# A change to a kernel

A Trainium2 kernel in raw Bass. Each change is traced through the code before it is run; then its result is given, and at the end why.

## The inputs

From the reference program:

~~~python
D_MODEL = 2048
BATCH = 1
SEQ = 256
DEPTH = 1
HEAD_DIM = 128
MIX_WIDTH = D_MODEL
A_HEADS = MIX_WIDTH // (2 * HEAD_DIM)
B_HEADS = MIX_WIDTH // (2 * HEAD_DIM)
A_WIDTH = A_HEADS * HEAD_DIM
B_WIDTH = B_HEADS * HEAD_DIM
DIFF_DIM = HEAD_DIM // 2
IN_WIDTH = 3 * A_WIDTH + 3 * B_WIDTH
DILATED_CONFIGS = ((128, 1), (512, 4), (2048, 16))
ROPE_THETA = 500000.0
ROPE_FRACTION = 4
D_FF = ((-(-8 * D_MODEL // 3) + 255) // 256) * 256
Q_BLOCK = 128
RMS_EPS = 1e-6
SUBLN_EPS = 1e-5
NEG_INF = -1e30
FOX_HEADS = 8
FOX_HD = 128
FOX_WIDTH = FOX_HEADS * FOX_HD
MLSTM_HEADS = 4
MLSTM_DQK = 128
MLSTM_DV = 256
MLSTM_QK_WIDTH = MLSTM_HEADS * MLSTM_DQK
MLSTM_V_WIDTH = MLSTM_HEADS * MLSTM_DV
MLSTM_CHUNK = 64
D_FF_2 = 5632
CONV_W = 3
EPS = 1e-6
OFF_FQ = 0
OFF_FK = OFF_FQ + FOX_WIDTH
OFF_FV = OFF_FK + FOX_WIDTH
OFF_FF = OFF_FV + FOX_WIDTH
OFF_MQ = OFF_FF + FOX_HEADS
OFF_MK = OFF_MQ + MLSTM_QK_WIDTH
OFF_MV = OFF_MK + MLSTM_QK_WIDTH
OFF_MO = OFF_MV + MLSTM_V_WIDTH
def setup_inputs(seed=0):
    out = dict(first_inputs(seed))
    for name, value in second_inputs(seed + 1).items():
        if name != "x":
            out[name + "_2"] = value
    return out
def setup_inputs(seed=0):
    import zlib
    import numpy as np
    out = dict(_drawn_inputs(seed))
    spreads = {}
    factors = {'lambda_qk': 8.0,
     'subln': 3.917,
     'norm_ffn': 3.302,
     'q_norm_g_2': 4.08,
     'k_norm_g_2': 3.201,
     'm_i_bias_2': 64.0,
     'conv_b_2': 4.135}
    for name, (base, spread) in spreads.items():
        noise = np.random.default_rng([zlib.crc32(name.encode()), seed]).standard_normal(out[name].shape)
        drawn = base * np.exp(spread * noise) if base else spread * noise
        out[name] = __import__('jax').numpy.asarray(drawn.astype(out[name].dtype))
    for name, factor in factors.items():
        out[name] = (out[name] * factor).astype(out[name].dtype)
    return out
~~~

## The kernel

This version passes the check below. Parts that the changes do not touch are left out, as marked.

~~~python
from contextlib import ExitStack
import math
import concourse.bass as bass
from concourse import mybir
F32 = mybir.dt.float32
F32R = mybir.dt.float32r
ALU = mybir.AluOpType
ACT = mybir.ActivationFunctionType
X = mybir.AxisListType.X
P = 128
D = 2048
S = 256
NT = S // P
KT = D // P
HEADS = 8
M_HEADS = 4
M_DV = 256
HALF = HEADS * P
# ... lines 19 to 24 left out
UK = 2
EARLY = 4
W = 512
NS = 4
WH = 384
C3 = 3 * HALF
# ... lines 31 to 36 left out
NG = HEADS + 2 * M_HEADS
# ... lines 38 to 40 left out
CONV_T = 2 * FF // P
def plan():
    phases, unit, by_act, by_dve = {}, 0, 0, 0
# ... lines 44 to 46 left out
        unit, by_act, by_dve = unit + units, by_act + act, by_dve + dve
    def ffn(name, by):
        for t, width in enumerate(THIRDS):
# ... lines 50 to 66 left out
PH = plan()
# ... lines 68 to 75 left out
START_BANKS = (4, 5, 6, 7, 2, 3, 4, 5)
FREE = 3
def at(i, c, step):
    return c if i is None else i * step + c
class Head:
    def __init__(self, i, first, per):
        self.i, self.first, self.per = i, first, per
# ... lines 83 to 112 left out
def two_blocks(nc, a, out):
    ctx = ExitStack()
    with ctx:
        def sb(name, shape, dt=F32):
            return ctx.enter_context(nc.sbuf_tensor(name, [P, *shape], dt))
        def sem(name):
            return ctx.enter_context(nc.semaphore(name))
# ... lines 120 to 122 left out
        raw = [sb(f"raw{j}", [UK, W]) for j in range(NS)]
# ... lines 124 to 147 left out
        junk = sb("junk", [W])
        neg_max, top = sb("neg_max", [NT, 2]), sb("top", [NT])
        den, rden = sb("den", [2, NT]), sb("rden", [2, NT])
        coef, floor = sb("coef", [NT]), sb("floor", [NT])
        head_ss, head_ms, head_rstd = sb("head_ss", [4]), sb("head_ms", [4]), sb("head_rstd", [4])
# ... lines 153 to 158 stand in the diff
        gz, lf, f_sum = sb("gz", [NT, NG]), sb("lf", [NT, NG]), sb("f_sum", [NT, NG])
        gt, a_gate = sb("gt", [NT, NG]), sb("a_gate", [NT, M_HEADS])
        gates_T = y[0:2 * NG, 0, :]
        h_norm = prob[:, 2 * S:4 * S].rearrange("p (t n) -> p t n", t=NT)
        ps = [ctx.enter_context(nc.psum_tensor(f"ps{j}", [P, W], F32)) for j in range(8)]
        pair = (ps[0:2], ps[2:4])
# ... lines 165 to 174 left out
        gain_final_bc = z2f[:, 8 * S:8 * S + D]
        fresh = [z2f[:, 2 * D + g * NT * W:2 * D + (g + 1) * NT * W].rearrange("p (t n) -> p t n", t=NT) for g in range(2)]
        merged = z1f[:, 0:NT * D].rearrange("p (t n) -> p t n", t=NT)
        gm_buf = z1f[:, NT * D:NT * (D + W)].rearrange("p (t n) -> p t n", t=NT)
        ga_buf = [[z2[:, 0, 0:W], z2[:, 1, 0:W]], [z2[:, 0, HALF:HALF + W], z2[:, 0, 2 * HALF:2 * HALF + W]],
                  [z1f[:, NT * (D + W):][:, t * W:(t + 1) * W] for t in range(NT)], [gm_buf[:, t, :] for t in range(NT)]]
# ... lines 181 to 184 left out
        sq_out0, sq_out1 = (v[:, D:3 * D].rearrange("p (t n) -> p t n", t=NT) for v in (z2f, z1f))
        raw_landed = [sem(f"raw_landed{j}") for j in range(NS)]
        hi_ready, lo_ready = sem("hi_ready"), sem("lo_ready")
        slot_used = sem("slot_used")
        by_act, by_dve = sem("evac_by_act"), sem("evac_by_dve")
        x_landed = [sem(f"x_landed{j}") for j in range(4)]
        rows_landed, ident_landed = sem("rows_landed"), sem("ident_landed")
        small_landed, late_landed, gate_w_landed, final_landed = sem("small_landed"), sem("late_landed"), sem("gate_w_landed"), sem("final_landed")
        const_set = sem("const_set")
        rows_T, gain_ready, gain_step = sem("rows_T"), sem("gain_ready"), sem("gain_step")
        kt_T, kt_hi, kt_lo = sem("kt_T"), sem("kt_hi"), sem("kt_lo")
        x_sq, part_sq, ss_ready = sem("x_sq"), sem("part_sq"), sem("ss_ready")
        ms_ready, rstd_ready, norm1_step = sem("ms_ready"), sem("rstd_ready"), sem("norm1_step")
        x_kept, fresh_ready = sem("x_kept"), sem("fresh_ready")
        lam_step, lam_exp, lam_ready = sem("lam_step"), sem("lam_exp"), sem("lam_ready")
        tok_u_T = [sem("tok_gate_T"), sem("tok_up_T")]
        ffn_scale, tok_tanh_ready, tok_T, tok_hi, tok_lo = (sem(n) for n in (
            "ffn_scale", "tok_tanh_ready", "tok_T", "tok_hi", "tok_lo"))
        tanh_ready, silu_step, act_hi, act_lo = sem("tanh_ready"), sem("silu_step"), sem("act_hi"), sem("act_lo")
        conv_start, conv_step = sem("conv_start"), sem("conv_step")
        gate_hi, gate_lo = sem("gate_hi"), sem("gate_lo")
        gates_done, gates_evac, gates_step, gates_act, log_f = (sem(n) for n in (
            "gates_done", "gates_evac", "gates_step", "gates_act", "log_f"))
        cum_done, cum_read, decay_ready = sem("cum_done"), sem("cum_read"), sem("decay_ready")
# ... lines 209 to 215 stand in the diff
        hf = HeadSems(sem, "fox", ("rope", "row_max", "coef", "mixed"))
        block = ctx.enter_context(nc.Block())
        ds = bass.ds
        def rows(w, k0=0, k1=None):
            r = w[k0:w.shape[0] if k1 is None else k1].rearrange("(u k p) n -> u p k n", k=UK, p=P)
            return [r[j] for j in range(r.shape[0])]
        def nothing(u):
            pass
        def done(early, units, g):
            return 2 * EARLY + (g + 1) * (units - EARLY) - 1 if early else (g + 1) * units - 1
        def multiplied(name, i, units, step):
            return slot_used, at(i, NS + PH[name][0] + units, step)
        def evac_free(sem_, name, col, i, g):
            return sem_, at(i, FREE + PH[name][col] + 2 * g - 2, 4)
        BY_ACT, BY_DVE = 1, 2
        SUMMED = {base: PH[name][BY_DVE] for base, name in ((KT, "out_a"), (2 * KT, "ffn1_down2"), (4 * KT, "out2"))}
        CAUSAL_COLS = ((0, 0, P), (1, P, S))
        @block.sync
        def _(sp):
            sp.dma_start(gain_rows[0:KT, 0, :], a["norm_attn"][0].rearrange("(k c) -> k c", c=P)).then_inc(rows_landed, 16)
            sp.dma_start(ident[:], a["c_ident"]).then_inc(ident_landed, 16)
            x_in = a["x"][0].rearrange("(t p) n -> p t n", p=P)
            def load_x(j):
                cols = slice(j * 2 * P, (j + 1) * 2 * P)
                if j >= 4:
                    sp.wait_ge(x_landed[j % 4], 16 * (j // 4))
                sp.dma_start(x[:, :, cols], x_in[:, :, cols]).then_inc(x_landed[j % 4], 16)
            load_x(0)
            def load(n, i, step, src, width):
                sp.wait_ge(lo_ready, at(i, n + 1, step))
                sp.dma_start(raw[n % NS][:, :, 0:width], src).then_inc(raw_landed[n % NS], 16)
            def heads_turn(name, i, c0, behind=None):
                cols = a["w_in"][0][:, c0:c0 + C3].rearrange("(u k p) (c n) -> u k p c n", k=UK, p=P, c=3)
                n = PH[name][0]
# ... lines 250 to 259 stand in the diff
            def stream(name, loops, parts):
                step = sum(len(units) for units, _, _ in parts)
                with sp.Fori(0, loops) as i:
                    n = PH[name][0]
                    for units, col, width in parts:
                        c = col(i)
                        for u in units:
                            src = u[:, :, ds(c, width)]
                            load(n, i, step, src, width)
                            n += 1
            def last_third(name, units):
                step = 2 * len(units)
                order = [(g, u) for us in (range(EARLY), range(EARLY, len(units))) for g in range(2) for u in us]
                for p, (g, u) in enumerate(order):
                    load(PH[name][0] + p, 0, step, units[u][:, :, g * W:(g + 1) * W], W)
                for p in range(step):
                    c = 2 * W + p // len(units) * W
                    load(PH[name][0] + p, 1, step, units[p % len(units)][:, :, c:c + W], W)
            def pairs(name, loops, units, c0, width):
                stream(name, loops, [(units, lambda i, g=g: i * (2 * width) + (c0 + g * width), width) for g in range(2)])
            w_in, w_out, w_in2 = a["w_in"][0], a["w_out"][0], a["w_in_2"][0]
# ... lines 281 to 289 left out
            for dst, src in late:
                sp.dma_start(dst, src).then_inc(late_landed, 16)
            with sp.Fori(0, 4) as i:
                heads_turn("in_a", i, 0)
            for i in range(2):
                for j in range(8):
                    n = PH["out_b"][0] + j
                    src, c = rows(w_out, HALF, D)[j % 4], (2 * i + j // 4) * W
                    if n < N_SPLIT and i == 0:
                        sp.wait_ge(lo_ready, n + 1)
                        for k in range(UK):
                            sp.dma_start(raw[n % NS][:, k, :], src[:, k, c:c + W]).then_inc(raw_landed[n % NS], 16)
# ... lines 302 to 304 left out
            with nc.allow_non_contiguous_dma("a few gate columns"):
                for c, off, n in ((0, OFF_GATES_F, HEADS), (HEADS, OFF_GATES_IF, 2 * M_HEADS)):
                    sp.dma_start(gate_w[:, :, c:c + n], w_in2[:, off:off + n].rearrange("(k p) n -> p k n", p=P))\
# ... lines 308 to 319 left out
            sp.dma_start(gain_final_bc, a["norm_final"].partition_broadcast(P)).then_inc(final_landed, 16)
            pairs("in_m", 3, rows(w_in2), OFF_M, W)
            pairs("in_f", 4, rows(w_in2), 0, WH)
            stream("gate_m", 4, [(rows(w_in2), lambda i: i * W + OFF_GM, W),
                                 (rows(a["w_proj_m_2"][0]), lambda i: (i + 1) * W - W, W)])
            pairs("gate_a", 2, rows(w_in2), OFF_GA, W)
            pairs("proj_a", 2, rows(a["w_proj_a_2"][0]), 0, W)
            pairs("out2", 2, rows(a["w_out_2"][0]), 0, W)
            ffn("ffn2", a["w_up_2"][0], a["w_up_2"][0], FF, a["w_down_2"][0])
# ... lines 329 to 349 stand in the diff
                if also:
                    pe.wait_ge(*also)
                for p, u in enumerate(us or range(units)):
                    n = PH[name][0] + u0 + p
# ... lines 354 to 359 stand in the diff
                        if k == 0:
                            between(u0 + p)
                    mm.then_inc(slot_used, 1)
                    behind(u0 + p)
            def early_groups(name, units, src, also, ready, behind):
                frees = [evac_free(by_dve, name, BY_DVE, 0, g) for g in range(2)]
                for g in range(2):
                    group(name, 0, 2 * units, g, units, src, 0, frees[g], ready=ready, behind=behind, u0=g * EARLY,
                          also=also if g else None, us=range(EARLY))
                for g in range(2):
                    group(name, 0, 2 * units, g, units, src, 0, None, ready=ready, behind=behind,
                          u0=2 * EARLY + g * (units - EARLY), us=range(EARLY, units))
            def tiles_ready(base):
                return lambda u: pe.wait_ge(kt_lo, base + UK * (u + 1))
            def turn_qk(s, h):
                pe.wait_ge(s.staged, h.upto())
                if s is hm:
                    pe.wait_ge(hm.y_lo, h.num(2, FREE))
                for c in range(2):
                    for t in range(NT):
                        mm = pe.transpose(ps[4][:, c * S + t * P:c * S + (t + 1) * P], stage[:, t, c, :], ident[:])
                mm.then_inc(s.qk_T, 1)
            def turn_p(s, src, blocks):
                for j, c in enumerate(blocks):
                    mm = pe.transpose(ps[4][:, j * P:(j + 1) * P], src[:, c:c + P], ident[:])
                mm.then_inc(s.p_T, 1)
            def values(s, h, z, col, width, blocks):
# ... lines 387 to 389 left out
                for t in range(NT):
                    keys = [kt for kt in range(2) if (t, kt) in blocks]
                    for kt in keys:
                        j = blocks[t, kt]
                        mm = pe.matmul(ps[7][:, t * width:(t + 1) * width], pT[:, j * P:(j + 1) * P],
                                       z[:, kt, ds(col, width)], start=kt == keys[0], stop=kt == keys[-1])
                mm.then_inc(s.pv, 1)
            def turn_y(s, h, bank, c0, tiles):
                pe.wait_ge(s.y, h.upto(2))
                for e in range(tiles):
                    for t in range(NT):
                        c = c0 + e * S + t * P
                        mm = pe.transpose(bank[:, c:c + P], y[:, t, e * P:(e + 1) * P], ident[:])
# ... lines 403 to 407 left out
            def start_T(j):
                for c in range(2):
                    for t in range(NT):
                        kt = 2 * j + c
                        mm = pe.transpose(ps[START_BANKS[j]][:, c * S + t * P:c * S + (t + 1) * P], x[:, t, kt * P:(kt + 1) * P], ident[:])
# ... lines 413 to 430 left out
            def diff_head(u, h):
# ... lines 432 to 434 left out
                if u == u_scores:
                    pe.wait_ge(hb.qkT, h.upto(2))
                    for t in range(NT):
                        for c in range(2):
                            e = slice(c * 64, (c + 1) * 64)
                            mm = pe.matmul(ps[5 + c][:, t * S:(t + 1) * S], qkT[e, 0, t * P:(t + 1) * P], qkT[e, 1, :],
                                           start=True, stop=True)
                            if t == NT - 1:
                                mm.then_inc(hb.scores, 1)
# ... lines 444 to 450 left out
            def dil_head(u, h, at_units=HEAD_STEPS):
# ... lines 452 to 454 left out
                if u == u_scores:
                    pe.wait_ge(ha.qkT, h.upto(2))
                    for t in range(NT):
                        mm = pe.matmul(ps[5][:, t * S:(t + 1) * S], qkT[:, 0, t * P:(t + 1) * P], qkT[:, 1, :],
                                       start=True, stop=True)
                    mm.then_inc(ha.scores, 1)
# ... lines 461 to 463 left out
                if u == u_values:
                    values(ha, h, z2, h.num(WH, 2 * P), P, FULL)
                if u == u_y:
                    turn_y(ha, h, ps[7], S, 1)
            def heads_turn(name, i, behind, ready=None, between=nothing):
                for g in range(2):
                    group(name, i, 16, g, 8, xT, 0, evac_free(by_act, name, BY_ACT, i, g), WH, ready=ready, behind=behind, between=between)
            def small_T():
# ... lines 472 to 475 left out
                for j in range(4):
                    mm = pe.transpose(ps[5][:, j * CONV_T:(j + 1) * CONV_T], conv_rows[:, j, :], ident[0:CONV_T, 0:CONV_T])
                mm.then_inc(rows_T, 1)
            xT, yT = (xT_hi, xT_lo), (yT_hi, yT_lo)
# ... lines 480 to 489 stand in the diff
                def behind(u):
                    diff_head(u + 6, Head(i, -2, 2))
                    diff_head(u - 2, Head(i, -1, 2))
                    diff_head(u - 10, Head(i, 0, 2))
# ... lines 494 to 508 left out
            pe.wait_ge(by_act, FREE + PH["out_b"][BY_ACT] - 2)
            pe.wait_ge(hb.y_lo, FREE + HEADS)
            for i in range(2):
                for g in range(2):
                    group("out_b", i, 8, g, 4, yT, HEADS, evac_free(by_dve, "out_b", BY_DVE, i, g),
                          behind=behind if i == 0 else nothing, also=(by_act, FREE + PH["out_b"][BY_ACT]) if g else None)
            def turn_x(q, base, summed=None):
                sem_, c0 = summed or (by_dve, FREE + SUMMED[base])
                pe.wait_ge(sem_, c0 + 2 * q + 2)
                pe.wait_ge(kt_lo, base + 4 * q - 4)
                for b in range(2):
                    for c in range(2):
                        for t in range(NT):
                            kt = 2 * b + c
                            mm = pe.transpose(ps[4 + 2 * (q % 2) + b][:, c * S + t * P:c * S + (t + 1) * P],
                                              fresh[q % 2][:, t, kt * P:(kt + 1) * P], ident[:])
                    mm.then_inc(kt_T, 1)
            def residual(name, units, src, kt0, base, summed=None, last=None, ready=None, also=None, first=nothing, early=False):
                for i in range(2):
# ... lines 528 to 539 left out
                    for g in range(2):
                        group(name, i, 2 * units, g, units, src, kt0, evac_free(by_dve, name, BY_DVE, i, g),
                              ready=ready, behind=behind, also=also if g else None)
            residual("out_a", 4, yT, 0, KT, ready=lambda u: pe.wait_ge(ha.y_lo, FREE + UK * (u + 1)))
            def turn_act(up, fg, i):
                pe.wait_ge(by_dve, at(i, FREE + PH[up][BY_DVE], 4))
                pe.wait_ge(tok_lo, at(i, FREE + 2 * fg, 2))
                for f in range(4):
                    for t in range(NT):
                        mm = pe.transpose(ps[4 + f // 2][:, f % 2 * S + t * P:f % 2 * S + (t + 1) * P],
                                          tok_act[:, t, f * P:(f + 1) * P], ident[:])
                mm.then_inc(tok_T, 1)
            def ffn1():
                fg0 = 0
                for t, width in enumerate(THIRDS):
                    up, down, n_fg, units = f"ffn1_up{t}", f"ffn1_down{t}", width // W, width // (UK * P)
# ... lines 556 to 567 left out
                    def first(u):
# ... lines 569 to 620 left out
            with pe.Fori(0, 4) as i:
                h = Head(i, 0, 1)
                def behind(u):
# ... lines 624 to 626 left out
                    if u == 2:
                        pe.wait_ge(diag_ready, h.upto(2))
                        for kt in range(2):
                            mm = pe.matmul(ps[5][:, kt * P:(kt + 1) * P], ones[:], diag[:, kt, :], start=True, stop=True)
                        mm.then_inc(decay_bc, 1)
                    if u == u_scores:
                        pe.wait_ge(hm.qkT, h.upto(2))
                        for t, c, n in CAUSAL_COLS:
                            mm = pe.matmul(ps[6][:, c:c + n], qkT[:, 0, t * P:(t + 1) * P], qkT[:, 1, 0:n], start=True, stop=True)
# ... lines 636 to 645 left out
            def fox_head(u, h, at_units):
# ... lines 647 to 649 left out
                if u == u_scores:
                    pe.wait_ge(hf.qkT, h.upto(2))
                    pe.wait_ge(diag_ready, h.upto(2, 2 * M_HEADS + 2))
                    for t, c, n in CAUSAL_COLS:
                        pe.matmul(ps[6][:, c:c + n], qkT[:, 0, t * P:(t + 1) * P], qkT[:, 1, 0:n], start=True, stop=False)
                        for kt in range(t + 1):
                            mm = pe.matmul(ps[6][:, c + kt * P:c + (kt + 1) * P], ones[:], diag[:, kt, :],
# ... lines 657 to 666 left out
            with pe.Fori(0, 4) as i:
                def behind(u):
                    fox_head(u, Head(i, 0, 1), FOX_M_STEPS)
                group("gate_m", i, 12, 0, 8, xT, 0, (by_act, at(i, FREE + PH["gate_m"][BY_ACT] - 2, 2)), behind=behind,
                      also=(hf.y_lo, Head(i, 0, 1).num(1, FREE)))
                group("gate_m", i, 12, 1, 4, yT, HEADS, (by_dve, at(i, FREE + PH["gate_m"][BY_DVE], 2)), behind=behind, u0=8)
            pe.wait_ge(by_act, FREE + PH["gate_a"][BY_ACT])
            with pe.Fori(0, 2) as i:
# ... lines 675 to 677 left out
                for g in range(2):
                    group("gate_a", i, 16, g, 8, xT, 0, evac_free(by_act, "gate_a", BY_ACT, i, g), behind=behind,
                          also=(by_dve, FREE + PH["gate_a"][BY_DVE]) if g else None)
            pe.wait_ge(by_act, FREE + PH["proj_a"][BY_ACT] - 2)
            merge = 3 * KT, (fresh_ready, 0)
            residual("proj_a", 4, yT, 0, *merge, ready=lambda u: pe.wait_ge(hf.y_lo, FREE + UK * (u + 1)),
                     also=(by_act, FREE + PH["proj_a"][BY_ACT]))
            residual("out2", 8, xT, 0, 4 * KT, last=merge, ready=tiles_ready(3 * KT))
            def turn_u(g, fg, i):
                pe.wait_ge(by_act, at(i, FREE + PH["ffn2_up0"][BY_ACT] + 4 * fg + 2 * g + 2, 4))
                pe.wait_ge(act_lo, at(i, FREE + 4 * fg, 4))
                for f in range(4):
                    for t in range(NT):
                        mm = pe.transpose(ps[4 + 2 * g + f // 2][:, f % 2 * S + t * P:f % 2 * S + (t + 1) * P],
                                          tok_u[g][:, t, f * P:(f + 1) * P], ident[:])
                mm.then_inc(tok_u_T[g], 1)
            def ffn2():
                fg0 = 0
                for t, width in enumerate(THIRDS):
                    up, down, n_fg, units = f"ffn2_up{t}", f"ffn2_down{t}", width // W, width // (UK * P)
                    def up_turn(i, behind):
                        for g in range(2):
                            group(up, i, 16, g, 8, yT, 0, evac_free(by_act, up, BY_ACT, i, g), ready=tiles_ready(4 * KT), behind=behind)
# ... lines 701 to 713 left out
                    def first(u):
                        if u == 0:
                            turn_u(1, fg0 + n_fg - 1, 0)
                    def act_ready(u):
                        pe.wait_ge(act_lo, FREE + 4 * fg0 + UK * (u + 1))
                    for i in range(2):
                        if t == 2 and i == 0:
                            early_groups(down, units, xT, None, act_ready, first)
# ... lines 722 to 728 stand in the diff
        def _(act):
            def split(n, i, step, width=W):
                loads = UK if n < N_SPLIT else 1
                before = 0 if n < N_SPLIT else (UK - 1) * N_SPLIT // NS
                act.wait_ge(raw_landed[n % NS], at(i, 16 * (loads * (n // NS + 1) + before), 16 * loads * step // NS))
                act.wait_ge(slot_used, at(i, n + 1, step))
                nc.scalar.activation(w_hi[n % NS][:, :, 0:width], raw[n % NS][:, :, 0:width], ACT.Copy).then_inc(hi_ready, 1)
            def turn(name, i, units, behind=nothing, width=W, ahead=True):
                for u in range(units):
# ... lines 738 to 743 stand in the diff
            def start_tile(kt):
                act.wait_ge(kt_T, kt // 2 + 1)
                if kt == 0:
                    act.wait_ge(gain_ready, 1)
# ... lines 748 to 756 stand in the diff
                act.wait_ge(*multiplied(name, i, 8 * (g + 1), step))
                for t in range(NT):
                    o = dst[t] if isinstance(dst, list) else dst[:, t, ds(col, width)]
                    nc.scalar.activation(o, pair[g][t][:, 0:width], func,
                                         scale=scale[:, t:t + 1]).then_inc(by_act, 1)
# ... lines 762 to 768 left out
            def squares(s, h, width, scale):
                act.wait_ge(s.rden, h.upto())
                act.wait_ge(s.pv, h.upto())
                for t in range(NT):
                    nc.scalar.activation(junk[:, t * width:(t + 1) * width], ps[7][:, t * width:(t + 1) * width], ACT.Square,
                                         scale=scale[:, t:t + 1], accum_out=head_ss[:, t:t + 1]).then_inc(s.sq, 1)
            def y_hi(s, h, bank, c0, tile0, tiles, scale):
                act.wait_ge(s.y_T, h.upto())
                for e in range(tiles):
                    nc.scalar.activation(yT_hi[:, ds(h.num(tiles * S, (tile0 + e) * S), S)], bank[:, c0 + e * S:c0 + (e + 1) * S],
                                         ACT.Copy, scale=scale(e)).then_inc(s.y_hi, 1)
            def diff_head(u, h):
# ... lines 781 to 783 left out
                if u == u_scores:
                    for c in range(2):
                        act.wait_ge(hb.row_max, h.upto(2, c + 1))
                        for t in range(NT):
                            nc.scalar.activation(prob[:, (2 * t + c) * S:(2 * t + c + 1) * S], ps[5 + c][:, t * S:(t + 1) * S],
                                                 ACT.Exp, bias=neg_max[:, t, c:c + 1],
                                                 accum_out=den[:, c, t:t + 1]).then_inc(hb.exps, 1)
# ... lines 791 to 796 left out
            def dil_head(u, h, at_units=HEAD_STEPS):
# ... lines 798 to 800 left out
                if u == u_scores:
                    act.wait_ge(ha.row_max, h.upto())
                    for t in range(NT):
                        nc.scalar.activation(prob[:, t * S:(t + 1) * S], mix[:, t * S:(t + 1) * S], ACT.Exp,
                                             bias=neg_max[:, 0, t:t + 1], accum_out=den[:, 0, t:t + 1]).then_inc(ha.exps, 1)
                if u == u_p:
                    p_out(ha, h, 2 * S)
                if u == u_y:
                    y_hi(ha, h, ps[7], S, 0, 1, lambda e: 1.0)
            def heads_out(u, name, i, z):
                for g in range(2):
# ... lines 812 to 825 stand in the diff
                heads_out(u, "in_b", 0, z1)
            turn("in_b", 0, 16, behind, WH)
            with act.Fori(1, 4) as i:
                def behind(u):
                    diff_head(u + 6, Head(i, -2, 2))
# ... lines 831 to 833 left out
                turn("in_b", i, 16, behind, WH)
            act.wait_ge(gain_ready, 3)
# ... lines 836 to 840 left out
            turn("in_a", 0, 16, behind, WH)
            with act.Fori(1, 4) as i:
# ... lines 843 to 847 left out
                turn("in_a", i, 16, behind, WH)
# ... lines 849 to 853 left out
            def row_squares(name, q, e):
                act.wait_ge(by_dve, FREE + PH[name][BY_DVE] + 2 * q + 2)
                for t in range(NT):
                    act.wait_ge(part_sq, FREE + 8 * e + 2 * q + t)
                    nc.scalar.activation(junk[:], fresh[q % 2][:, t, :], ACT.Square, accum_out=part_ss[:, t, q:q + 1]).then_inc(part_sq, 1)
            def x_hi(q, base, dst, gain0):
                for j in range(4):
                    kt = 4 * q + j
                    act.wait_ge(kt_T, (base + kt) // 2 + 1)
# ... lines 863 to 879 left out
            def ffn1():
                fg0 = 0
                for t, width in enumerate(THIRDS):
                    up, down, n_fg, units = f"ffn1_up{t}", f"ffn1_down{t}", width // W, width // (UK * P)
# ... lines 884 to 905 left out
                    def first(u):
# ... lines 907 to 1022 left out
            def ffn2():
                fg0 = 0
                for t, width in enumerate(THIRDS):
                    up, down, n_fg, units = f"ffn2_up{t}", f"ffn2_down{t}", width // W, width // (UK * P)
# ... lines 1027 to 1068 left out
                    for i in range(2):
                        turn(down, i, 2 * units, behind if i == 0 else nothing, ahead=t < 2 or i == 0)
# ... lines 1071 to 1073 left out
        def _(dve):
# ... lines 1075 to 1077 left out
            def split(n, i, step, width=W):
                dve.wait_ge(hi_ready, at(i, n + 1, step))
                v.tensor_tensor(w_lo[n % NS][:, :, 0:width], raw[n % NS][:, :, 0:width], f32(w_hi[n % NS][:, :, 0:width]),
                                ALU.subtract).then_inc(lo_ready, 1)
            def turn(name, i, units, behind=nothing, width=W, ahead=True):
                for u in range(units):
                    if ahead or u + NS < units:
                        split(PH[name][0] + NS + u, i, units, width if u + NS < units else W)
                    behind(u)
            dve.wait_ge(rows_T, 1)
            v.tensor_copy(gain[:, 0:KT], ps[0][:, 0:KT]).then_inc(gain_ready, 1)
            dve.wait_ge(gain_ready, 1)
            def start_tiles(u):
                for kt in (2 * u, 2 * u + 1):
                    dve.wait_ge(kt_hi, 2 * u + 2)
                    c = slice(kt * S, (kt + 1) * S)
# ... lines 1094 to 1101 stand in the diff
                dve.wait_ge(rows_T, 2)
                v.tensor_copy(gain[:, G_FFN:N_GAIN], ps[4][:, 0:N_GAIN - G_FFN]).then_inc(gain_ready, 1)
                dve.wait_ge(rows_T, 3)
                v.tensor_copy(conv[:], ps[5][:, 0:4 * CONV_T]).then_inc(gain_ready, 1)
                dve.wait_ge(lam_step, 1)
                v.tensor_reduce(lam_t[:, 0:2], lam_prod, X, ALU.add).then_inc(lam_step, 1)
            def more_parameters():
                dve.wait_ge(gain_ready, 3)
# ... lines 1110 to 1119 left out
                v.tensor_scalar(minus_lam[:], lam_t[:, 4:5], -LAM_INIT, None, ALU.add).then_inc(lam_ready, 1)
# ... lines 1121 to 1125 left out
            def y_lo(s, h, bank, c0, tile0, tiles, scale):
                dve.wait_ge(s.y_hi, h.upto(tiles))
# ... lines 1128 to 1131 left out
            def diff_head(u, h):
                _, u_scores, _, _, u_y = HEAD_STEPS
                if u == u_scores:
# ... lines 1135 to 1143 left out
                    for t in range(NT):
                        c0, c1 = (prob[:, (2 * t + c) * S:(2 * t + c + 1) * S] for c in range(2))
                        v.scalar_tensor_tensor(mix[:, t * S:(t + 1) * S], c1, coef[:, t:t + 1], c0, ALU.mult, ALU.add).then_inc(hb.mixed, 1)
# ... lines 1147 to 1153 left out
            def dil_head(u, h, at_units=HEAD_STEPS):
                _, u_scores, _, _, u_y = at_units
                if u == u_scores:
                    dve.wait_ge(ha.scores, h.upto())
                    v.scalar_tensor_tensor(mix[:], ps[5][:], HEAD_SCALE, ln_count[:], ALU.mult, ALU.add).then_inc(ha.masked, 1)
# ... lines 1159 to 1164 left out
                    dve.wait_ge(ha.rden, h.upto())
                    dve.wait_ge(ha.pv, h.upto())
                    y_out(ha, h, P, rden[:, 0])
                if u == u_y:
                    y_lo(ha, h, ps[7], S, 0, 1, lambda e: 1.0)
# ... lines 1170 to 1178 stand in the diff
            with dve.Fori(1, 4) as i:
                def behind(u):
                    diff_head(u + 6, Head(i, -2, 2))
                    diff_head(u - 2, Head(i, -1, 2))
                    diff_head(u - 10, Head(i, 0, 2))
                turn("in_b", i, 16, behind, WH)
# ... lines 1185 to 1188 left out
                dil_head(u - 10, Head(0, 0, 0))
            turn("in_a", 0, 16, behind, WH)
            with dve.Fori(1, 4) as i:
                def behind(u):
                    dil_head(u + 6, Head(i, -2, 2))
# ... lines 1194 to 1202 stand in the diff
                def behind(u):
                    if i == 0:
                        dil_head(u + 6, Head(0, 6, 0))
                        dil_head(u, Head(0, 7, 0), LAST_DIL_STEPS)
                    for g in range(2):
                        if u == 4 * g + 3:
                            add_in_place("out_b", i, g, 4)
                turn("out_b", i, 8, behind)
            def add_fresh(name, q, units, e, early=False):
                i, g = q // 2, q % 2
                dve.wait_ge(*multiplied(name, i, done(early and i == 0, units, g) + 1, 2 * units))
                dve.wait_ge(x_kept, FREE + 4 * e + 2 * i)
                dve.wait_ge(part_sq, FREE + 8 * e + 4 * i)
                for t in range(NT):
                    v.tensor_tensor(fresh[g][:, t, :], x[:, t, q * W:(q + 1) * W], pair[g][t][:], ALU.add).then_inc(by_dve, 1)
            def x_lo(q, base, hi, lo, gain0):
                for j in range(4):
                    kt = 4 * q + j
                    dve.wait_ge(kt_hi, base + kt // 2 * 2 + 2)
                    c = slice(kt * S, (kt + 1) * S)
                    scale = 0.5 if gain0 is None else gain[:, gain0 + kt:gain0 + kt + 1]
# ... lines 1224 to 1238 left out
            def sum_squares(e):
                dve.wait_ge(part_sq, FREE + 8 * (e + 1))
                v.tensor_reduce(ss[:], part_ss[:], X, ALU.add).then_inc(ss_ready, 1)
            residual("out_a", 4, KT, xT_hi, xT_lo, G_FFN, lambda q: add_fresh("out_a", q, 4, 0))
            def ffn1():
                fg0 = 0
                for t, width in enumerate(THIRDS):
                    up, down, n_fg, units = f"ffn1_up{t}", f"ffn1_down{t}", width // W, width // (UK * P)
# ... lines 1247 to 1279 left out
                    def first(u):
# ... lines 1281 to 1435 left out
            def ffn2():
                fg0 = 0
                for t, width in enumerate(THIRDS):
                    up, down, n_fg, units = f"ffn2_up{t}", f"ffn2_down{t}", width // W, width // (UK * P)
# ... lines 1440 to 1452 left out
                    def up_half(i, half):
                        fs = (2 * half, 2 * half + 1)
                        done = 8 + 4 * half
# ... lines 1456 to 1460 left out
                        for f in fs:
                            dve.wait_ge(*stepped(i, done + 2 + f % 2 + 1))
# ... lines 1463 to 1494 left out
                    for i in range(2):
                        def behind(u):
                            if i == 0:
                                late(u, n_fg - 1)
                            if u == 0 and i == 0 and t == 0:
                                dve.wait_ge(x_kept, FREE + 12)
# ... lines 1501 to 1507 stand in the diff
        @block.gpsimd
        def _(pool):
            g_ = nc.gpsimd
            g_.memset(ones[:], 1.0).then_inc(const_set, 1)
            g_.memset(minus_half[:], -0.5).then_inc(const_set, 1)
            for dst, eps in ((eps_diff, P * SUBLN_EPS), (eps_mlstm, M_DV * RMS_EPS), (eps_fox, P * RMS_EPS)):
                g_.memset(dst[:], eps).then_inc(const_set, 1)
            for j in range(NS):
                g_.memset(raw[j][:, :, WH:W], 0.0).then_inc(const_set, 1)
            pool.sem_inc(lo_ready, NS)
            pool.sem_inc(slot_used, NS)
            for s in (by_act, by_dve, tok_lo, act_lo, part_sq, x_kept, *(h.qk_T for h in (hb, ha, hm, hf)), *(h.ms for h in (hb, hm, hf)),
# ... lines 1520 to 1531 left out
            pool.wait_ge(lo_ready, NS + 1)
            for dst, src in small:
                pool.dma_start(dst, src).then_inc(small_landed, 16)
            pool.wait_ge(const_set, N_CONST)
            def factor(n, dst):
# ... lines 1537 to 1543 stand in the diff
                pool.wait_ge(by_act, h.num(2, FREE + PH[phase][BY_ACT] + 2))
                pool.wait_ge(s.qk_T, h.num(1, FREE))
                g_.tensor_copy(stage[:].rearrange("p t c n -> p t (c n)"), z[:, :, ds(h.num(WH), 2 * P)]).then_inc(s.rope, 1)
                pool.wait_ge(s.rope, h.upto(4, 1))
                r = stage[:].rearrange("p t c (e n) -> p (t c e) n", e=heads4)
                u = rot_u[:].rearrange("p (k n) -> p k n", n=rot)
                w = rot_v[:].rearrange("p (k n) -> p k n", n=rot)
                g_.tensor_tensor(u, r[:, :, 0:rot], table[:, 0], ALU.mult).then_inc(s.rope, 1)
                g_.tensor_tensor(w[:, :, 0:half], r[:, :, half:rot], table[:, 1, :, 0:half], ALU.mult).then_inc(s.rope, 1)
                g_.tensor_tensor(w[:, :, half:rot], r[:, :, 0:half], table[:, 1, :, half:rot], ALU.mult).then_inc(s.rope, 1)
                pool.wait_ge(s.rope, h.upto(4))
                g_.tensor_tensor(r[:, :, 0:rot], u, w, ALU.add).then_inc(s.staged, 1)
            def head_factor(s, h, n, sq, eps):
                pool.wait_ge(s.sq, h.upto(sq))
                g_.tensor_tensor(head_ms[:, 0:n], head_ss[:, 0:n], eps[:, 0:n], ALU.add).then_inc(s.ms, 1)
                pool.wait_ge(s.ms, h.num(1, FREE + 1))
                g_.tensor_tensor(head_rstd[:, 0:n], head_ms[:, 0:n], minus_half[:, 0:n], ALU.pow).then_inc(s.rstd, 1)
# ... lines 1561 to 1569 left out
            def keep(name):
                with pool.Fori(0, 2) as i:
                    for g in range(2):
                        pool.wait_ge(by_dve, at(i, FREE + PH[name][BY_DVE] + 2 * g + 2, 4))
                        g_.tensor_copy(x[:, :, ds(i * (2 * W) + g * W, W)], fresh[g]).then_inc(x_kept, 1)
            keep("out_a")
            pool.wait_ge(ss_ready, 1)
            factor(2, rstd).then_inc(rstd_ready, 1)
            pool.wait_ge(rstd_ready, 2)
            g_.tensor_scalar(half_r[:], rstd[:], 0.5, None, ALU.mult).then_inc(ffn_scale, 1)
            pool.wait_ge(ffn_scale, 1)
            g_.tensor_tensor(half_r_sq[:], rstd[:], half_r[:], ALU.mult).then_inc(ffn_scale, 1)
# ... lines 1582 to 1588 stand in the diff
            pool.wait_ge(norm1_step, 2)
            g_.tensor_scalar(half_rstd2[:], rstd2[:], 0.5, None, ALU.mult).then_inc(rstd_ready, 1)
            pool.wait_ge(by_act, FREE + PH["in_f"][BY_ACT])
            pool.wait_ge(ha.qk_T, FREE + HEADS)
            with pool.Fori(0, 4) as i:
                h = Head(i, 0, 1)
                pool.wait_ge(hm.qk_T, h.num(1, FREE))
                src = z1[:, :, 0:2 * M_HEADS * P].rearrange("p t (c n) -> p t c n", c=2)[:, :, :, ds(h.num(P), P)]
                g_.tensor_copy(stage[:], src).then_inc(hm.staged, 1)
                head_factor(hm, h, NT, 2, eps_mlstm)
            pool.wait_ge(hm.qk_T, FREE + M_HEADS)
            with pool.Fori(0, 8) as i:
# ... lines 1601 to 1606 left out
                g_.tensor_tensor(stage[:], z, r, ALU.mult).then_inc(hf.staged, 1)
# ... lines 1608 to 1610 left out
_INS = ['x', 'norm_attn', 'w_in', 'lambda_qk', 'subln', 'w_out', 'norm_ffn', 'w_gate', 'w_up', 'w_down', 'norm_final',
# ... lines 1612 to 1652 left out
~~~

## The check

Each version is built for the chip and then run in the instruction-level simulator with its race detector on. The run must end, and the outputs must be finite and agree with the reference within bounds. A version can fail by a data race, a semaphore race, a deadlock, NaN or inf, wrong values, a read of memory that it has not written, or a refusal by the build. The simulator fills memory that was never written with NaN and refuses most reads of bytes that still belong to an earlier tile. The race detector takes semaphore waits and drains, with what follows from them, as order. Queue order serves between TensorE's matmuls and transposes, except in the row-tile case below; on another engine it does not order a compute instruction's write after an earlier compute instruction's read, whatever the distance. It also counts as data races, when nothing orders them, two engines on one PSUM bank and 32-partition quadrant, reads included; two matmuls from different row tiles of one tiling mode into one bank and quadrant; and two Pool instructions in which different Q7 cores both read or both write the same 16 partitions, the cores being counted from each operand's start partition. A wait on an engine's compute instruction covers its earlier compute instructions. Most reads of SBUF or PSUM bytes last written under another tensor's name are refused, padding included.

## Change 1, to the kernel above

~~~diff
--- before.py
+++ after.py
@@ -153,6 +153,7 @@
         eps_diff, eps_mlstm, eps_fox = (sb(n, [4]) for n in ("eps_diff", "eps_mlstm", "eps_fox"))
         part_ss = sb("part_ss", [NT, 4])
         ss, ms = sb("ss", [NT]), sb("ms", [NT])
+        half_ss = sb("half_ss", [2, NT])
         rstd, rstd_n, rstd2, half_rstd2 = sb("rstd", [NT]), sb("rstd_n", [NT]), sb("rstd2", [NT]), sb("half_rstd2", [NT])
         half_r, half_r_sq = sb("half_r", [NT]), sb("half_r_sq", [NT])
         diag = sb("diag", [NT, P])
@@ -209,7 +210,7 @@
         diag_ready, decay_bc, den_part, floor_ready = sem("diag_ready"), sem("decay_bc"), sem("den_part"), sem("floor_ready")
         norm_step, gates_copied = sem("norm_step"), sem("gates_copied")
         x2_ready, warm = sem("x2_ready"), sem("warm")
-        stored = sem("stored")
+        stored, half_done = sem("stored"), sem("half_done")
         hb = HeadSems(sem, "diff", ("masked", "raw_max"))
         ha = HeadSems(sem, "dil", ("raw_max", "coef", "mixed", "sq", "ms", "rstd"))
         hm = HeadSems(sem, "mlstm", ("rope",))
@@ -250,10 +251,11 @@
                 for g in range(2):
                     for u in range(8):
                         src = [cols[u][k][:, :, ds(at(i, g * P, 2 * P), P)] for k in range(UK)]
-                        sp.wait_ge(lo_ready, at(i, n + 1, 16))
-                        for k in range(UK):
-                            sp.dma_start(raw[n % NS][:, k, 0:WH].rearrange("p (c n) -> p c n", c=3), src[k])\
-                              .then_inc(raw_landed[n % NS], 16)
+                        if n > 0:
+                            sp.wait_ge(lo_ready, at(i, n + 1, 16))
+                            for k in range(UK):
+                                sp.dma_start(raw[n % NS][:, k, 0:WH].rearrange("p (c n) -> p c n", c=3), src[k])\
+                                  .then_inc(raw_landed[n % NS], 16)
                         n += 1
                         if behind:
                             behind(8 * g + u)
@@ -329,21 +331,22 @@
             out_v = out[0].rearrange("(t p) n -> p t n", p=P)
             for g in range(4):
                 cols = slice(g * W, (g + 1) * W)
-                sp.wait_ge(by_dve, FREE + PH["ffn2_down2"][BY_DVE] + 2 * g + 2)
-                sp.dma_start(out_v[:, :, cols], x[:, :, cols]).then_inc(stored, 16)
-            sp.wait_ge(stored, 16 * 4)
+                for tiles in ((slice(0, 1), slice(1, 2)) if g == 3 else (slice(0, NT),)):
+                    sp.wait_ge(by_dve, FREE + PH["ffn2_down2"][BY_DVE] + 2 * g + tiles.stop)
+                    sp.dma_start(out_v[:, tiles, cols], x[:, tiles, cols]).then_inc(stored, 16)
+            sp.wait_ge(stored, 16 * 5)
         @block.tensor
         def _(pe):
-            def by_token(acc, src, kt, n, k, width, first, last):
+            def by_token(acc, src, kt, n, k, width, first, last, tiles=range(NT)):
                 hi, lo = src
-                for t in range(NT):
+                for t in tiles:
                     q = slice(kt * S + t * P, kt * S + (t + 1) * P)
                     o = acc[t][:, 0:width]
                     pe.matmul(o, hi[:, q], w_hi[n % NS][:, k, 0:width], start=first, stop=False)
                     pe.matmul(o, hi[:, q], w_lo[n % NS][:, k, 0:width], start=False, stop=False)
                     mm = pe.matmul(o, lo[:, q], w_hi[n % NS][:, k, 0:width], start=False, stop=last)
                 return mm
-            def group(name, i, step, g, units, src, kt0, free, width=W, ready=None, behind=nothing, u0=None, also=None, us=None, between=nothing):
+            def group(name, i, step, g, units, src, kt0, free, width=W, ready=None, behind=nothing, u0=None, also=None, us=None, between=nothing, halves=False):
                 u0 = g * units if u0 is None else u0
                 if free:
                     pe.wait_ge(*free)
@@ -354,6 +357,12 @@
                     if ready:
                         ready(u)
                     pe.wait_ge(lo_ready, at(i, NS + n + 1, step))
+                    if halves and u == units - 1:
+                        for t in range(NT):
+                            for k in range(UK):
+                                mm = by_token(pair[g], src, kt0 + u * UK + k, n, k, width, False, k == UK - 1, (t,))
+                            mm.then_inc(half_done if t == 0 else slot_used, 1)
+                        continue
                     for k in range(UK):
                         j = u * UK + k
                         mm = by_token(pair[g], src, kt0 + j, n, k, width, j == 0, j == units * UK - 1)
@@ -480,10 +489,10 @@
             def behind(u):
                 if u < 6:
                     start_more(2 + u)
-                if u == 9:
+                if u == 8:
                     small_T()
-                if u == 10:
-                    pe.wait_ge(gain_ready, 3)
+                if u in (10, 11):
+                    pe.wait_ge(gain_ready, u - 8)
                 diff_head(u - 10, Head(0, 0, 0))
             heads_turn("in_b", 0, behind, tiles_ready(0), lambda u: start_more(1) if u == 0 else None)
             with pe.Fori(1, 4) as i:
@@ -722,7 +731,7 @@
                             continue
                         for g in range(2):
                             group(down, i, 2 * units, g, units, xT, 0, evac_free(by_dve, down, BY_DVE, i, g), ready=act_ready,
-                                  behind=first if i == 0 else nothing)
+                                  behind=first if i == 0 else nothing, halves=t == 2 and i == 1 and g == 1)
                     fg0 += n_fg
             ffn2()
         @block.scalar
@@ -738,6 +747,9 @@
                     if ahead or u + NS < units:
                         split(PH[name][0] + NS + u, i, units, width if u + NS < units else W)
                     behind(u)
+            first_rows = a["w_in"][0][0:UK * P, C3:2 * C3].rearrange("(k p) (c n) -> k p c n", k=UK, c=3)
+            for k in range(UK):
+                act.dma_start(raw[0][:, k, 0:WH].rearrange("p (c n) -> p c n", c=3), first_rows[k][:, :, 0:P]).then_inc(raw_landed[0], 16)
             act.wait_ge(const_set, N_CONST)
             nc.scalar.activation(junk[:, 0:4], eps_diff[:], ACT.Exp).then_inc(warm, 1)
             act.wait_ge(warm, 1)
@@ -748,9 +760,12 @@
                 nc.scalar.activation(xT_hi[:, kt * S:(kt + 1) * S], ps[START_BANKS[kt // 2]][:, kt % 2 * S:(kt % 2 + 1) * S],
                                      ACT.Copy, scale=gain[:, G_ATTN + kt:G_ATTN + kt + 1]).then_inc(kt_hi, 1)
             for u in range(NS):
+                split(u, None, 0, WH)
                 start_tile(2 * u)
                 start_tile(2 * u + 1)
-                split(u, None, 0, WH)
+            def half_squares(t, half):
+                c = slice(half * (D // 2), (half + 1) * (D // 2))
+                nc.scalar.activation(sq_out0[:, t, c], x[:, t, c], ACT.Square, accum_out=half_ss[:, half, t:t + 1]).then_inc(x_sq, 1)
             def squares_of_x(t, dst):
                 nc.scalar.activation(dst[:, t, :], x[:, t, :], ACT.Square, accum_out=ss[:, t:t + 1]).then_inc(x_sq, 1)
             def evac(name, i, g, dst, col, width, scale, func=ACT.Copy, step=16):
@@ -812,14 +827,19 @@
                     if u == 8 * g + 7:
                         evac(name, i, g, z, at(i, g * WH, 2 * WH), WH, rstd)
             def behind(u):
+                if u in (1, 2):
+                    half_squares(u - 1, 0)
+                if u == 3:
+                    for j in range(4):
+                        act.wait_ge(x_landed[j], 32)
+                if u in (3, 4):
+                    half_squares(u - 3, 1)
                 if u < NS:
                     start_tile(2 * (NS + u))
                     start_tile(2 * (NS + u) + 1)
-                if u in (3, 4):
-                    squares_of_x(u - 3, sq_out0)
                 if u == 6:
                     act.wait_ge(rstd_ready, 1)
-                if u == 10:
+                if u == 9:
                     act.wait_ge(lam_step, 2)
                     nc.scalar.activation(lam_t[:, 2:4], lam_t[:, 0:2], ACT.Exp).then_inc(lam_exp, 1)
                 diff_head(u - 10, Head(0, 0, 0))
@@ -1094,8 +1114,8 @@
                     v.scalar_tensor_tensor(xT_lo[:, c], ps[START_BANKS[kt // 2]][:, kt % 2 * S:(kt % 2 + 1) * S],
                                            gain[:, G_ATTN + kt:G_ATTN + kt + 1], f32(xT_hi[:, c]), ALU.mult, ALU.subtract).then_inc(kt_lo, 1)
             for u in range(NS):
+                split(u, None, 0, WH)
                 start_tiles(u)
-                split(u, None, 0, WH)
             def parameters():
                 dve.wait_ge(small_landed, 16 * N_SMALL)
                 v.tensor_tensor(lam_prod, lam_in[:, 0:4:2, :], lam_in[:, 1:4:2, :], ALU.mult).then_inc(lam_step, 1)
@@ -1170,9 +1190,9 @@
             def behind(u):
                 if u < NS:
                     start_tiles(NS + u)
+                if u == 8:
+                    parameters()
                 if u == 9:
-                    parameters()
-                if u == 10:
                     more_parameters()
                 diff_head(u - 10, Head(0, 0, 0))
             turn("in_b", 0, 16, behind, WH)
@@ -1194,9 +1214,14 @@
                     dil_head(u - 2, Head(i, -1, 2))
                     dil_head(u - 10, Head(i, 0, 2))
                 turn("in_a", i, 16, behind, WH)
-            def add_in_place(name, i, g, units, early=False):
-                dve.wait_ge(*multiplied(name, i, done(early, units, g) + 1, 2 * units))
+            def add_in_place(name, i, g, units, early=False, halves=False):
+                if not halves:
+                    dve.wait_ge(*multiplied(name, i, done(early, units, g) + 1, 2 * units))
                 for t in range(NT):
+                    if halves and t == 0:
+                        dve.wait_ge(half_done, 1)
+                    if halves and t == 1:
+                        dve.wait_ge(*multiplied(name, i, done(early, units, g) + 1, 2 * units))
                     c = ds(at(i, g * W, 2 * W), W)
                     v.tensor_tensor(x[:, t, c], x[:, t, c], pair[g][t][:], ALU.add).then_inc(by_dve, 1)
             for i in range(2):
@@ -1501,7 +1526,7 @@
                             early = t == 2 and i == 0
                             for g in range(2):
                                 if u == done(early, units, g):
-                                    add_in_place(down, i, g, units, early)
+                                    add_in_place(down, i, g, units, early, t == 2 and i == 1 and g == 1)
                         turn(down, i, 2 * units, behind, ahead=t < 2 or i == 0)
                     fg0 += n_fg
             ffn2()
@@ -1537,7 +1562,9 @@
                 g_.tensor_scalar(ms[:], ss[:], 1.0 / D, RMS_EPS, ALU.mult, ALU.add).then_inc(ms_ready, 1)
                 pool.wait_ge(ms_ready, n)
                 return g_.tensor_tensor(dst[:], ms[:], minus_half[:, 0:NT], ALU.pow)
-            pool.wait_ge(x_sq, 2)
+            pool.wait_ge(x_sq, 4)
+            g_.tensor_tensor(ss[:], half_ss[:, 0, :], half_ss[:, 1, :], ALU.add).then_inc(x_sq, 1)
+            pool.wait_ge(x_sq, 5)
             factor(1, rstd).then_inc(rstd_ready, 1)
             def rope_head(s, h, phase, z, table, heads4, rot):
                 half = rot // 2
@@ -1582,7 +1609,7 @@
             keep("ffn1_down2")
             pool.wait_ge(ss_ready, 2)
             factor(3, rstd).then_inc(rstd_ready, 1)
-            pool.wait_ge(x_sq, 4)
+            pool.wait_ge(x_sq, 7)
             factor(4, rstd_n).then_inc(norm1_step, 1)
             pool.wait_ge(norm1_step, 1)
             g_.tensor_tensor(rstd2[:], rstd[:], rstd_n[:], ALU.mult).then_inc(norm1_step, 1)
~~~

### Trace

1. The diff, in order.
 - New SBUF tensor `half_ss` [P,2,NT] and new semaphore `half_done`.
 - SP `heads_turn`: wait and two DMAs now stand under `if n > 0:`; touches `raw[0]`, `raw_landed[0]`.
 - SP output: group 3 is stored as two tiles; `stored` target becomes 80.
 - PE `by_token` takes `tiles`; `group` takes `halves`, with increments on `half_done` and `slot_used`; banks ps[2], ps[3].
 - PE start: `small_T` at u 8, `gain_ready` waits of 2 and 3 at u 10 and 11.
 - PE ffn2 down: `halves` for t 2, i 1, g 1.
 - ACT: two DMAs into `raw[0]`; `split` before `start_tile`; `half_squares` in four pieces; exp at u 9.
 - DVE: `split` before `start_tiles`; `parameters` at u 8, `more_parameters` at u 9; `add_in_place` with `halves`.
 - Pool: `x_sq` waits of 4, 5 and 7, and an add of the two halves into `ss`.

2. `half_ss`. Four floats per partition, 16 bytes. Written by `accum_out=half_ss[:, half, t:t + 1]` for both halves and both tiles, four distinct columns. Pool waits `x_sq, 4`, so all four are written before its add. The add increments `x_sq` to 5 and Pool waits for 5 before `factor` reads `ss`. The later two `squares_of_x` bring it to 7, matching `pool.wait_ge(x_sq, 7)`. The counts agree.

3. Does `half_squares` read `x` before it lands? At u 1 and 2 it reads columns 0:1024, chunks 0 to 3 of 256. The start loop of ACT has run `start_tile(0..7)`, which waits `kt_T` to 4; those transposes read exactly chunks 0 to 3, so their data came first. Columns 1024:2048 are chunks 4 to 7, and ACT waits `x_landed[j], 32` for all four j at u 3. Each second load waits for 16 on its semaphore, so 32 means both loads are complete. Closed.

4. ACT's DMA into `raw[0]`. Source is `a["w_in"][0][0:UK * P, C3:2 * C3]`, rows 0:256, with columns 0:P of each of three 1024-wide parts. That is unit 0 of the B heads. The two DMAs write columns 0:384 while Pool's memset writes `raw[j][:, :, WH:W]`, columns 384:512, so the bytes are disjoint. They raise `raw_landed[0]` by 32. `split(0, None, 0, WH)` waits `16 * (loads * 1 + 0)`, which is 32 with `loads = UK`. That agrees. An ACT-issued DMA needs nothing of Pool.

5. SP's `if n > 0:`. Which units does it skip? `n = PH[name][0]` is set at each call of `heads_turn`, and `n += 1` follows each unit. The turn number enters only through `at(i, n + 1, 16)` and `at(i, g * P, 2 * P)`; n itself never includes i. Splits begin with `split(u, None, 0, WH)` for u 0 to 3, and `turn("in_b", 0, 16, ...)` continues at `PH[name][0] + NS + u`. Phase `in_b` therefore starts at unit 0, so n is 0 at g 0, u 0 of every `in_b` call, not only the first.

6. Are there later `in_b` calls? The SP lines that call `in_b` are left out. The consumers are printed: ACT and DVE run `Fori(1, 4)` with `turn("in_b", i, 16, behind, WH)`, and PE runs its matching `Fori(1, 4)`. Units 16, 32 and 48 must be loaded by someone. ACT's DMA is issued once, before all loops, and covers only unit 0. `heads_turn` is the SP routine for this layout, and its only load is now absent at n 0 for any i.

7. Counts in turn 0. Slot 0 holds units 0, 4, 8 and 12. ACT brings 32, SP brings 3 × 32, so `raw_landed[0]` is 128. Units 1 to 15 load normally: unit 4 waits `lo_ready >= 5`, met by the initial 4 plus unit 0's split.

8. Counts at i = 1. SP skips the unit with n 0, meaning unit 16. For n 1, 2, 3 it loads units 17, 18 and 19 into slots 1 to 3. At n 4 it waits `lo_ready >= 4 + 1 + 16 = 21`. This needs 4 initial plus 17 splits, units 0 to 16.

9. Who splits unit 16? For in-phase turns, `split(PH[name][0] + NS + u, i, units, ...)` with i 0 and u 12 gives n = 16. That n's wait is on `raw_landed[0]`. If n is below `N_SPLIT`, the target is 16 × (2 × 5) = 160. A smaller `N_SPLIT` would change the formula, but it is hidden; an `in_b` unit loads in two halves by the printed loop, so 160 is the amount five loads give. Available is 128. ACT stops there, before `hi_ready` for unit 16; DVE stops on `hi_ready`, `lo_ready` stays at 20, and SP stops at 21. The next possible increment of `raw_landed[0]` is SP's unit 20, behind that wait. The cycle is closed: ACT waits on SP, SP on DVE, DVE on ACT.

10. Could another increment satisfy ACT's wait? The printed increments of `raw_landed[n % NS]` are SP loads and ACT's two early DMAs. SP is in order and stuck in this phase. No printed line helps.

11. Remaining places. `halves`: the last unit multiplies tile 0 fully into ps[2] and then raises `half_done`; tile 1 goes to ps[3] and raises `slot_used` by 1, the same total as before. DVE reads ps[2] after `half_done >= 1` while PE writes only ps[3], another bank. `first` is False, which is right because an earlier unit opened the group. The skipped `behind` is `nothing` at i 1.

12. Output stores: for g 3, `tiles.stop` is 1 then 2, so the waits are +7 and +8; for g below 3 it is `2 * g + 2`. Five stores raise `stored` to 80. These agree.

13. Start reorder. `split(0)` before `start_tile(0)` needs only the landed weights and the initial `slot_used`; DVE's split needs `hi_ready`. PE's first transposes, `start_T(0)`, do not need the splits in order to start, and the splits that the later ones wait for come earlier on ACT and DVE than the tiles that those transposes feed, so no cycle appears. `small_T` at PE u 8 precedes DVE's `parameters` at u 8 and ACT's exp at u 9. The exact bank guards within `small_T` are left out.

14. Weighing. The load of unit 16 is missing on every schedule, and it is met in the first eighth of the run, before the last-phase changes. No race was found before it. The only escape would be an unseen SP caller that loads units 16, 32 and 48 by another route. The forecast is a hang in the second turn of `in_b`.

Verdict before the run: it deadlocks (chance of passing: 6 in 100).

### Result

The version deadlocked.

~~~text
DeadlockException: Deadlock detected!
simulate(): machine quiescent with 10 timeline(s) still parked — deadlock:
  Core 0: DVE waits for ACT, ACT waits for SP, SP waits for DVE.
  The program has branches, so an instruction said to be still to come may never run.
  Core 0: DVE is stuck at I-16526 (TensorTensor, kernel.py:1100): hi_ready (Sem104) is 16 and must be >= 17. ACT I-12762 (Activation, kernel.py:744) would add 1, but comes 1 instruction after I-12761, where ACT is stuck; 603 more instructions would add to it.
  Core 0: ACT is stuck at I-12761 (EventSemaphore, just before kernel.py:744): raw_landed0 (Sem100) is 128 and must be >= 160. SP I-166 (DMACopy, kernel.py:257) would add 16, but comes 1 instruction after I-20228, where SP is stuck; 93 more instructions would add to it.
  Core 0: SP is stuck at I-20228 (FusedRegOps, just before kernel.py:257): lo_ready (Sem105) is 20 and must be >= 21. DVE I-16526 (TensorTensor, kernel.py:1100) would add 1, but DVE is stuck at it; 587 more instructions would add to it.
  Core 0: PL is stuck at I-19991 (TensorTensor, kernel.py:1585): diff_sq (Sem183) is 0 and must be >= 2. ACT I-12776 (Activation, kernel.py:7
~~~

## Trying a fix

Steps 5 to 9 found this: raw_landed0 at 128 below ACT's 160, hi_ready at 16 below DVE's 17, lo_ready at 20 below SP's 21. The `if n > 0:` guard must skip only turn 0's first unit, which ACT loads.

~~~diff
--- before.py
+++ after.py
@@ -252,5 +252,5 @@
                     for u in range(8):
                         src = [cols[u][k][:, :, ds(at(i, g * P, 2 * P), P)] for k in range(UK)]
-                        if n > 0:
+                        if n > 0 or not (i is None or (isinstance(i, int) and i == 0)):
                             sp.wait_ge(lo_ready, at(i, n + 1, 16))
                             for k in range(UK):
~~~

Unit 16 is loaded again after `lo_ready` reaches 17, so `raw_landed[0]` gets 128 + 32 = 160; units 32 and 48 follow alike. Turn 0 still takes unit 0 from ACT alone. The risk is the left-out SP caller: the test needs turn 0 called with a plain 0 or None, likely because its `behind` loads `x` once. Were turn 0 inside a loop, unit 0 would be loaded twice. The later halves and bank guards have not run yet, but their printed counts agree. Chance of passing: 86 in 100.

The patched version passed the check.

The run confirms that unit 16 and the later turns' first units load again, on the simulator only, since the patched version was not run on a chip. The patch cures the fault and gives up no part of the change: ACT still brings in unit 0. It rested on a guess at the left-out SP caller, that turn 0 comes with a plain 0 or None; the pass bears it out. No hunk was tested alone.

## Why change 1 failed

The rule that decides the case: a guard on `n` cannot tell turns apart, because `n = PH[name][0]` restarts on every call and the turn enters only through `at(i, ...)`. Before the change every unit was loaded unconditionally. The rule comes from the code. The Trainium skill's page on debugging hangs names unsatisfiable semaphore waits as a cause, so a chip would hang too (not run).

The trace in hindsight. The forecast was right. Step 5 decided it, and steps 7 to 9 gave the counts that the message gives. Step 6 rested on left-out callers and step 9 on a hidden `N_SPLIT`; the message settles both, with SP parked before its load and ACT needing the amount of five loads. Step 14's "first eighth of the run" was not counted there.

The result also settles step 13's start order as free of deadlock, since 16 splits completed. Pool being parked later, on `diff_sq`, shows that the `x_sq` waits of 4 and 5 were met. The `halves` and output-store code of steps 11 and 12 was not reached in the failing run; the patched version ran it and passed, which agrees with both steps.

To carry over. When a load is moved to another queue and the old one is guarded by a unit number, check whether that number includes the loop turn. Run the guard for the first unit of the second turn and count the slot's semaphore against the consumer's wait.
